# A change to a kernel

A Trainium2 kernel in Tile. Each change is traced through the code before it is run; then its result is given, and at the end why.

## The inputs

From the reference program:

~~~python
D_MODEL = 1024
BATCH = 1
SEQ = 1024
DEPTH = 1
DEC_BATCH = 1
DEC_SEQ = 32
PAST_LEN = 128
CHUNK = 64
SSM_WIDTH = 256
SSM_GROUP = 16
SSM_GROUPS = SSM_WIDTH // SSM_GROUP
SSM_STATE = 64
SGU_WIDTH = 256
SGU_CHUNK = 128
SGU_GROUPS = 4
SGU_GROUP_DIM = SGU_WIDTH // SGU_GROUPS
SB_HEADS = 8
SB_HEAD_DIM = 64
SB_WIDTH = SB_HEADS * SB_HEAD_DIM
SB_BLOCK = 128
N_BRANCH = 3
FFN_HIDDEN = ((8 * D_MODEL + 3 * 256 - 1) // (3 * 256)) * 256
IN_WIDTH = SSM_WIDTH + 2 * SGU_WIDTH + 3 * SB_WIDTH + N_BRANCH * D_MODEL
IN_SPLITS = (SSM_WIDTH,
             SSM_WIDTH + SGU_WIDTH,
             SSM_WIDTH + 2 * SGU_WIDTH,
             SSM_WIDTH + 2 * SGU_WIDTH + SB_WIDTH,
             SSM_WIDTH + 2 * SGU_WIDTH + 2 * SB_WIDTH,
             SSM_WIDTH + 2 * SGU_WIDTH + 3 * SB_WIDTH)
EPS = 1e-6
kernel_name = "hybrid_stream_s5_gmlp_stickbreak_step"
~~~

The reference program's inputs, by name, type and shape:

~~~text
x_prompt: float32 [1, 1024, 1024]
x_sample: float32 [1, 32, 1024]
state_ssm_re: float32 [1, 1, 16, 64]
state_ssm_im: float32 [1, 1, 16, 64]
cache_sb_k: float32 [1, 1, 8, 128, 64]
cache_sb_v: float32 [1, 1, 8, 128, 64]
norm_mix: float32 [1, 1024]
w_in: float32 [1, 1024, 5376]
ssm_a_re: float32 [1, 16, 64]
ssm_a_im: float32 [1, 16, 64]
ssm_b_re: float32 [1, 16, 64, 16]
ssm_b_im: float32 [1, 16, 64, 16]
ssm_c_re: float32 [1, 16, 16, 64]
ssm_c_im: float32 [1, 16, 16, 64]
ssm_d: float32 [1, 256]
ssm_log_dt: float32 [1, 16]
ssm_w_glu: float32 [1, 256, 512]
sgu_norm: float32 [1, 256]
sgu_w: float32 [1, 4, 128, 128]
sgu_b: float32 [1, 4, 128]
w_branch_a: float32 [1, 256, 1024]
w_branch_b: float32 [1, 256, 1024]
w_branch_c: float32 [1, 512, 1024]
w_out: float32 [1, 1024, 1024]
norm_ffn: float32 [1, 1024]
w_gate_up: float32 [1, 1024, 5632]
w_down: float32 [1, 2816, 1024]
norm_final: float32 [1024]
~~~

## The kernel

This version passes the check below. Parts that the changes do not touch are left out, as marked.

~~~python
import math
from contextlib import ExitStack
import concourse.bass as bass
import concourse.tile as tile
from concourse import mybir
from concourse._compat import with_exitstack
from concourse.masks import make_identity
F32 = mybir.dt.float32
F32R = mybir.dt.float32r
BF16 = mybir.dt.bfloat16
I32 = mybir.dt.int32
AF = mybir.ActivationFunctionType
OP = mybir.AluOpType
TP, TS = 1024, 32
T = TP + TS
DM = 1024
KT = DM // 128
NA = 512
NB = T - NA
HALF = (NA, NB)
CHUNKS = ((0, 0, 512, 0), (1, 0, 272, 512), (1, 272, 272, 784))
BLOCKS = tuple((128 * b, 128, b // 4, 128 * (b % 4)) for b in range(8)) + ((1024, 32, 1, 512),)
# ... lines 23 to 25 left out
NP = 134
PI2 = 2.0 * math.pi
def dram_bcast(ap, n, off=0):
    return bass.AP(tensor=ap.tensor, offset=ap.offset + off, ap=[[0, 128], [1, n]])
# ... lines 30 to 37 left out
def trunk_kernel(ctx: ExitStack, tc: tile.TileContext,
# ... lines 39 to 45 left out
    v, g, s, pe, sp = nc.vector, nc.gpsimd, nc.scalar, nc.tensor, nc.sync
    PSUM, DRAM = bass.MemoryType.PSUM, bass.MemoryType.DRAM
    def pool(name, bufs=1, space=None):
        if space is DRAM:
            return tc.tile_pool(name=name, bufs=bufs, space=space)
        if space is not None:
            return tc.tile_pool(name=name, bufs=bufs, space=space, reuse_waits="tile")
        return tc.tile_pool(name=name, bufs=bufs, reuse_waits="tile")
    consts = ctx.enter_context(pool("consts"))
    dram = ctx.enter_context(pool("dram", 1, DRAM))
    rings = []
    hx = ctx.enter_context(pool("hx", 4))
    xp, xs = x_prompt[0], x_sample[0]
    win = w_in[0].rearrange("(k p) c -> p k c", p=128)
    def x_rows(b):
        return xp[128 * b:128 * b + 128] if b < 8 else xs
    q_d = [dram.tile([2, 2, 64, T], F32, name=f"q_d{i}") for i in range(4)]
    k_d = [dram.tile([2, 2, 64, T], F32, name=f"k_d{i}") for i in range(4)]
    v_d = [dram.tile([TP + 1, 128], F32, name=f"v_d{i}") for i in range(4)]
    dv_d = [dram.tile([128, 12, 2, 64], F32, name=f"dv_d{i}") for i in range(NH)]
    vs_d = dram.tile([32, 512], F32, name="vs_d")
    us_d = dram.tile([256, 8, NP], F32, name="us_d")
    ys_d = dram.tile([256, 8, NP], F32, name="ys_d")
    AHEAD = (7, 4)
# ... lines 70 to 76 stand in the diff
    v.tensor_copy(identb, ident)
    maskb = consts.tile([128, 128], BF16, name="maskb")
    v.memset(maskb, 0.0)
    g.affine_select(maskb, maskb, pattern=[[-1, 128]], base=0, channel_multiplier=1,
                    compare_op=OP.is_gt, fill=-1e30)
    def split_weights(src, hi=None, lo=None):
        wh = hi if hi is not None else rings[-1].tile([128, 1024], F32R, name="wh")
        wl = lo if lo is not None else rings[-1].tile([128, 1024], F32R, name="wl")
        raw = rings[-1].tile([128, 1024], F32, name="raw", bufs=2)
# ... lines 86 to 96 left out
    def fm_unit(src, c0):
        return [a.rearrange("p (k c) -> p k c", c=128) for a in split_weights(src[:, :, c0:c0 + 128])]
    def tm_units(src, c0):
        us = [split_weights(src[:, 4 * i:4 * i + 4, c0:c0 + 256]) for i in range(2)]
        return [[a.rearrange("p (k c) -> p k c", c=256) for a in u] for u in us]
    def tm_sample(ps, xt2, us):
        for k in range(KT):
            for e in range(2):
                pe.matmul(ps, xt2[:, k, :], us[k // 4][e][:, k % 4], start=(k == 0 and e == 0), stop=(k == KT - 1 and e == 1))
    def add_pair(dst, ps, tmp):
        s.activation(tmp, ps[32:64], AF.Copy)
        v.tensor_add(dst, ps[0:32], tmp)
    def tm_dense(ps, xt, off, rows, us):
        for k in range(KT):
            mm3(ps, xt[0][:, k, off:off + rows], xt[1][:, k, off:off + rows],
                us[k // 4][0][:, k % 4], us[k // 4][1][:, k % 4], k == 0, k == KT - 1)
    def mm3(ps, ah, al, bh, bl, start, stop):
        pe.matmul(ps, ah, bh, start=start, stop=False)
        pe.matmul(ps, ah, bl, start=False, stop=False)
        pe.matmul(ps, al, bh, start=False, stop=stop)
    def fm_dense(ps, unit, xt, o, n, k0=0, nk=KT):
# ... lines 118 to 124 left out
    def rstd_of(wk, ss, rows, more=EPS):
# ... lines 126 to 133 left out
        for _ in range(3):
# ... lines 135 to 137 left out
    def rms_rstd(wk, src, rows):
        ss = wk.tile([128, 1], F32, name="rs_ss", bufs=2)
# ... lines 140 to 149 stand in the diff
                k = 4 * q + e
                pe.transpose(pt[:, 128 * e:128 * e + rows], dst[:, 128 * k:128 * k + 128], ident[0:rows, 0:rows])
            pv = pt.rearrange("p (a b) -> p a b", b=128)[:, :, 0:rows]
            hi = hl[0][:, 4 * q:4 * q + 4, off:off + rows]
            s.activation(hi, pv, AF.Copy)
            lo = hl[1][:, 4 * q:4 * q + 4, off:off + rows]
            v.tensor_sub(lo, pv, hi.bitcast(F32))
# ... lines 157 to 172 stand in the diff
            return ps1.tile([128, 512], F32, name="p_" + tag, tag=tag)
        early = [True]
        turn_d = [0]
        def ps_dense():
            turn_d[0] += 1
            return ps_tile("av" if early[0] and turn_d[0] % 2 else "d")
        def ps_side():
            return ps_tile("t" if early[0] else "d")
        QS = sam.tile([128, 4, 128], F32, name="QS")
# ... lines 182 to 242 stand in the diff
        unit_next = []
        unit_depth = [1]
        def next_unit(c0):
            assert unit_order[unit_at[0]] == c0
            unit_at[0] += 1
            unit = unit_next.pop(0) if unit_next else fm_unit(win, c0)
# ... lines 249 to 251 left out
        def qk_dense(wk, kk, hp):
# ... lines 253 to 270 left out
            rest = []
            for which in (1, 0):
                unit = next_unit(768 + 512 * which + 128 * hp)
                dst = (q_d, k_d)[which][hp]
                for h, o, n, t0 in CHUNKS:
                    ps = ps_dense()[:, 0:n]
                    for i, c in enumerate(fm_steps(ps, unit, xn[h], o, n)):
                        yield c
                        if i in (3, 7) and rest and not which:
# ... lines 280 to 286 stand in the diff
                        s.activation(full, ps, AF.Copy)
                    v.tensor_sub(qe[:, 1, 0:n], full, qe[:, 0, 0:n].bitcast(F32))
                    for h2 in range(2):
                        sp.dma_start(dst[h2].rearrange("l d t -> d l t")[:, :, t0:t0 + n],
                                     qe[64 * h2:64 * h2 + 64, :, 0:n].bitcast(F32))
                    tc.cur_priority += SOONER
# ... lines 293 to 297 left out
                if which:
                    v.tensor_copy(KS[:, hp, 128:160], k32[:, TP:T])
                    rest = list(range(5))
        def sgu_consts(wk):
            WT = wk.tile([128, 4, 128], F32, name="WT")
            BB = wk.tile([128, 2, 128], F32, name="BB")
            gs = wk.tile([128, 256], F32, name="gs")
            sp.dma_start(gs, dram_bcast(sgu_norm, 256))
            sp.dma_start(WT, sgu_w[0].rearrange("g t s -> t g s"))
            for h2 in range(2):
# ... lines 308 to 314 stand in the diff
            s.activation(WT, pt.rearrange("p (a b) -> p a b", b=128), AF.Copy)
            g.affine_select(WT, WT, pattern=[[0, 4], [1, 128]], base=0, channel_multiplier=-1,
                            compare_op=OP.is_ge, fill=0.0)
            last = wk.tile([128, 1], F32, name="last")
            v.tensor_scalar(last, ident[:, 127:128], -1.0, None, op0=OP.add)
            held = []
            def load_values(i):
                va = vk.tile([128, 12, 64], F32, name="vda")
                vt = vk.tile([128, 12, 2, 64], F32R, name="vdt")
                for r0, tl in enumerate((va, vt[:, :, 0, :].bitcast(F32))):
                    src = v_d[i // 2][r0:r0 + TP, 64 * (i % 2):64 * (i % 2) + 64].rearrange("(b s) c -> s b c", s=128)
# ... lines 326 to 328 left out
            def differences():
                i, va, vt = held.pop()
                hi = vt[:, :, 0, :]
                vb = hi.bitcast(F32)
                v.tensor_sub(va[:, 0:8], va[:, 0:8], vb[:, 0:8])
                v.scalar_tensor_tensor(va[:, 8:12], vb[:, 8:12], last, va[:, 8:12], op0=OP.mult, op1=OP.add)
                s.activation(hi, va, AF.Copy)
# ... lines 336 to 341 stand in the diff
                vb = wk.tile([128, 256], F32, name="vb", bufs=2)
                if b == 8:
                    ps = ps_dense()[0:64, 0:256]
                    tm_sample(ps, xn2, us)
                    add_pair(vb[0:32], ps, wk.tile([32, 256], F32, name="jk", bufs=1))
                    s.activation(vb[0:32], vb[0:32], AF.Copy, accum_out=sm)
# ... lines 348 to 356 left out
                v.scalar_tensor_tensor(VN[0:rows, b], vb[0:rows], r, gs[0:rows], op0=OP.mult, op1=OP.mult)
                if b == 8:
                    sp.dma_start(sgu_v_s[0, 0], VN[0:32, 8])
                fill(1.5)
                if held:
# ... lines 362 to 378 stand in the diff
                    for c in range(4 if q < 2 else 1):
                        for h2 in range(2):
                            gi = 2 * ft + h2
                            if q < 2:
                                pe.matmul(pm[64 * h2:64 * h2 + 64, 128 * c:128 * c + 128],
                                          VN[:, 4 * q + c, 64 * gi:64 * gi + 64], WT[:, gi, :], start=True, stop=True)
                            else:
                                pe.matmul(pm[64 * h2:64 * h2 + 64, 0:32], VN[0:32, 8, 64 * gi:64 * gi + 64],
                                          WT[0:32, gi, 0:32], start=True, stop=True)
                    yt = wk.tile([128, 512], F32, name="yt", bufs=2)
                    if q < 2:
                        v.tensor_add(yt.rearrange("p (a b) -> p a b", b=128), pm.rearrange("p (a b) -> p a b", b=128),
                                     BB[:, ft, None, :].to_broadcast([128, 4, 128]))
# ... lines 392 to 435 stand in the diff
            v.tensor_copy(s0, sm[:, 2:4, :])
            are, aim, ld = [sm[:, n, :] for n in (0, 1, 4)]
            cnt = [5]
            def new():
                cnt[0] += 1
# ... lines 441 to 443 left out
            def exp(dst, src):
# ... lines 445 to 452 left out
                v.tensor_scalar(dst, rr, 1.0 / math.factorial(8), 1.0 / math.factorial(7), op0=OP.mult, op1=OP.add)
                for n in range(6, -1, -1):
# ... lines 455 to 461 stand in the diff
            v.tensor_mul(ang, aim, dt)
            v.tensor_scalar(k, ang, 1.0 / PI2, None, op0=OP.mult)
# ... lines 464 to 466 left out
            src = ang
            for c in (c1, c2, PI2 - c1 - c2):
                v.scalar_tensor_tensor(r, k, -c, src, op0=OP.mult, op1=OP.add)
                src = r
# ... lines 471 to 547 left out
            v.tensor_mul(fr, fr, den)
            v.tensor_mul(fi, ni, are)
# ... lines 550 to 555 stand in the diff
            fb = [a[:, :, None].to_broadcast([128, 8, 16]) for a in (fr, fi)]
            cmul(v, tb[:, 0], tb[:, 1], Br, Bi, braw[:, 0], braw[:, 1], fb[0], fb[1])
            big = pl.tile([128, 2, 8, 8, 16], F32, name="big")
            tg = pl.tile([128, 2, 4, 9, 16], F32, name="tg")
            halves = (slice(0, 4), slice(4, 8))
            for h in halves:
                pb = [a[:, h, 7::-1][:, :, :, None].to_broadcast([128, 4, 8, 16]) for a in (Pr, Pi)]
# ... lines 563 to 570 stand in the diff
                    pt = ps_tile("z")
# ... lines 572 to 583 stand in the diff
                pc = [a[:, h, :, None].to_broadcast([128, 4, 9, 16]) for a in (Pr, Pi)]
                cc = [CT[:, n, h, None, :].to_broadcast([128, 4, 9, 16]) for n in range(2)]
                cmul(v, tg[:, 0], tg[:, 1], CAr[:, h], CAi[:, h], cc[0], cc[1], pc[0], pc[1])
            v.tensor_scalar(CAi, CAi, -1.0, None, op0=OP.mult)
            Bd = pl.tile([128, 2, 8, 32], F32, name="Bd", tag="te")
            g.memset(Bd, 0.0)
            for n, a in enumerate((Br, Bi)):
                for g2 in range(2):
# ... lines 592 to 599 stand in the diff
                pt = ps_tile("z")
                for e in range(4):
                    gp = 4 * q + e
                    o = pt[0:32, 128 * e:128 * e + 128]
                    pe.matmul(o, Bd[:, 0, gp, :], flat(CAr[:, gp, 0:8, :]), start=True, stop=False)
# ... lines 605 to 610 stand in the diff
            eye = pl.tile([32, 16], F32, name="eye")
            v.tensor_add(eye, ident[0:32, 0:16], ident[0:32, 16:32])
            td = pl.tile([32, 8, 16], F32, name="td")
            v.tensor_mul(td, eye[:, None, :].to_broadcast([32, 8, 16]), dc[:, :, None].to_broadcast([32, 8, 16]))
# ... lines 615 to 617 left out
            for j in range(8):
# ... lines 619 to 628 stand in the diff
                for h, o, n, t0 in CHUNKS:
                    ps = ps_dense()[:, 0:n]
                    fm_dense(ps, unit, xn[h], o, n)
                    w = ua.rearrange("p j n -> p n j")
                    n0, pr = t0 // 8, min(n, TP - t0)
                    s.activation(w[:, n0:n0 + pr // 8, :], ps[:, 0:pr].rearrange("p (n j) -> p n j", j=8), AF.Copy)
# ... lines 635 to 641 stand in the diff
                sp.dma_start(U[16 * j:16 * j + 16], us_d.rearrange("(g c) j n -> j c g n", c=16)[j])
            fill(10)
            V = pl.tile([128, 2, 8, NP], F32, name="V", tag="s5b", bufs=4)
            for gp in range(8):
                pv = ps_tile("z")
# ... lines 647 to 688 left out
            for q in range(6):
                py = ps_tile("z")
                h2, h = q % 2, 64 * (q % 2)
                gs = list(range(3 * (q // 2), min(8, 3 * (q // 2) + 3)))
# ... lines 693 to 705 left out
            s.activation(G, G, AF.Sigmoid, scale=2.0 * math.sqrt(2.0 / math.pi))
# ... lines 707 to 713 stand in the diff
            yl = pl.tile([128, 2, 8 * NP], F32R, name="yl", tag="s5b", bufs=4)
            s.activation(yh, yg, AF.Copy)
            v.tensor_sub(yl, yg, yh.bitcast(F32))
            wh, wl = [gw[:, e].rearrange("p (k c) -> p k c", c=512) for e in range(2)]
            n = 2 * NP
            za = pl.tile([128, 2, T], F32, name="za", tag="s5b", bufs=4)
            for c in range(4):
                for m in range(2):
                    pz = []
# ... lines 723 to 729 stand in the diff
                        pz.append(ps)
                    sg = pl.tile([128, 2 * NP], F32, name="sgl", bufs=1)
                    s.activation(sg, pz[1], AF.Sigmoid)
                    p3 = pz[0].rearrange("p (j n) -> p j n", n=NP)
                    s3 = sg.rearrange("p (j n) -> p j n", n=NP)
                    for lo, cnt, base in ((0, 128, 0), (129, 4, TP)):
# ... lines 736 to 743 stand in the diff
                kt = at.tile([128, TP], F32R, name="kst", bufs=3)
                sp.dma_start(kt.bitcast(F32), k_d[hp][h2].rearrange("l d t -> (l d) t")[:, 0:TP])
                return kt
            def load_values(hp, h2):
                vt = at.tile([128, 12, 2, 64], F32R, name="vt", bufs=3)
# ... lines 749 to 755 stand in the diff
            qs = {}
            def load_q(hp, tp, h2):
                q2 = at.tile([128, 2, 256], F32R, name="q2", bufs=3)
                for e in range(2):
                    sp.dma_start(q2[64 * e:64 * e + 64].bitcast(F32),
                                 q_d[hp][h2].rearrange("l d t -> d l t")[:, :, 256 * tp:256 * tp + 256])
                qs[hp, tp, h2] = q2
            def scores(u, tt):
                hp, tp, h2 = u
                kst = heads[hp, h2][0]
                q2 = qs[u]
# ... lines 767 to 770 left out
                om = at.tile([128, 1024], F32, name="om", bufs=4)
                for c0, w in cs:
# ... lines 773 to 780 left out
                    s.activation(om[:, c0:c0 + e], z[:, 0:e], AF.Sigmoid, scale=-0.125)
                rev = om[:, 0:n][:, ::-1]
# ... lines 783 to 788 stand in the diff
                diag = p == tp
                for e in range(4):
                    if diag and e == 0:
                        continue
                    sb, tt = 2 * p + 1 - e // 2, e % 2
# ... lines 794 to 804 stand in the diff
            def apply(u, p, wh, wl):
                hp, tp, h2 = u
                if (hp, tp) not in avs:
                    avs[hp, tp] = ps_tile("av")
                av2 = avs[hp, tp]
                av = av2[:, 256 * h2:256 * h2 + 256]
                vt = heads[hp, h2][1]
                for i in range(2):
                    b = 8 + p if p == tp and i == 0 else 2 * p + 1 - i
                    lhs = vt[:, b].rearrange("p l d -> p (l d)")
# ... lines 815 to 826 stand in the diff
                if i < len(units):
                    hp, tp, h2 = units[i]
                    new = (hp, h2) not in heads
                    if new:
                        heads[hp, h2] = [load_head(hp, h2)]
# ... lines 832 to 867 stand in the diff
            s.activation(KS[:, :, 0:128], pt.rearrange("p (a b) -> p a b", b=128), AF.Copy)
# ... lines 869 to 873 left out
            po = ps_tile("av")
            fill(3)
            for gr in range(2):
                z = ps_tile("z")
                for e in range(4):
# ... lines 879 to 885 stand in the diff
                v.memset(om[:, 160:161], 1.0)
                for e in range(4):
                    for a, fv in ((sg, 0.0), (om, 1.0)):
                        d = a[32 * e:32 * e + 32, 128:160]
                        g.affine_select(d, d, pattern=[[-1, 32]], base=0, channel_multiplier=1,
                                        compare_op=OP.is_gt, fill=fv)
                rev = om[:, 0:160][:, ::-1]
                v.tensor_tensor_scan(rev, rev, rev, 1.0, op0=OP.mult, op1=OP.bypass)
                v.tensor_mul(sg, sg, om[:, 1:161])
                fill(5)
# ... lines 896 to 902 stand in the diff
                for e in range(4):
                    h = 2 * e + gr
# ... lines 905 to 914 stand in the diff
                for h, o, n, t0 in CHUNKS:
                    if h != half:
# ... lines 917 to 923 stand in the diff
        credit = [0.0]
# ... lines 925 to 931 stand in the diff
                    tasks.pop(0)
# ... lines 933 to 967 stand in the diff
    rings.append(ctx.enter_context(pool("ring", 4)))
    late = ctx.enter_context(pool("late", 1))
    hy = ctx.enter_context(pool("hy", 4))
    ps2 = ctx.enter_context(pool("ps2", 6, PSUM))
    hS = late.tile([32, 1024], F32, name="hS")
    mt2 = late.tile([128, 8, 64], F32R, name="mt2")
    gb = late.tile([128, 1024], F32, name="gb", tag="g", bufs=1)
    def ps_any():
        return ps2.tile([128, 512], F32, name="p2", tag="p2")
    H = [None, None]
    def h_rows(b):
        return H[b // 4][:, b % 4, :] if b < 8 else hS
    def load_h(half, after):
        H[half] = hx.tile([128, 4, 1024], F32, name=f"h{half}", tag="hx")
        v.tensor_copy(H[half][:, 0, 0:1], after[:, 0:1])
        sp.dma_start(H[half], xp[NA * half:NA * half + NA].rearrange("(b t) c -> t b c", t=128))
        if half:
            sp.dma_start(hS, xs)
# ... lines 986 to 991 stand in the diff
        def gate(m):
            sig = []
            for br in range(3):
                sg = wk.tile([128, NB], F32, name="sgg", bufs=6)
                sig.append(sg)
# ... lines 997 to 999 left out
                unit = fm_unit(win, 2304 + 1024 * br + 128 * m)
                for o, n in parts:
                    pg = ps_any()[:, 0:n]
                    fm_dense(pg, unit, xn[half], o, n)
                    s.activation(sg[:, o:o + n], pg, AF.Sigmoid)
            return sig
# ... lines 1006 to 1017 stand in the diff
            bu = [a.rearrange("p (k c) -> p k c", c=128) for a in split_weights([wa[:, :, c], wb[:, :, c], wc[:, :, c]])]
            acc = wk.tile([128, NB], F32, name="acc", bufs=2)
            for br, (k0, nk) in enumerate(((0, 2), (2, 2), (4, 4))):
# ... lines 1021 to 1038 left out
    def out_proj(half, mt):
        wo = w_out[0].rearrange("(k p) c -> p k c", p=128)
        for q in range(4):
            us = tm_units(wo, 256 * q)
# ... lines 1043 to 1057 left out
        for b, (t0, rows, h, off) in enumerate(BLOCKS):
# ... lines 1059 to 1074 left out
        sp.dma_start(gfin, bass.AP(tensor=norm_final.tensor, offset=norm_final.offset, ap=[[0, 128], [1, 1024]]))
# ... lines 1076 to 1169 left out
def kernel(**inputs):
# ... lines 1171 to 1176 left out
    for name in _INS:
        a = _np.ascontiguousarray(inputs[name])
        arrays[f"in_{name}_dram"] = a
        args.append(nc.dram_tensor(f"in_{name}_dram", a.shape, mybir.dt.from_np(a.dtype), kind="ExternalInput").ap())
    for i, shape in enumerate(_OUTS):
        args.append(nc.dram_tensor(f"out_{i}_dram", shape, F32, kind="ExternalOutput").ap())
# ... lines 1183 to 1186 left out
~~~

## The check

Each version is built for the chip and then run in the instruction-level simulator with its race detector on. The run must end, and the outputs must be finite and agree with the reference within bounds. A version can fail by a data race, a semaphore race, a deadlock, NaN or inf, wrong values, a read of memory that it has not written, or a refusal by the build. The simulator fills memory that was never written with NaN and refuses most reads of bytes that still belong to an earlier tile. Tile gives a tile its slot at its first write; tiles of one tag take their slots in the order in which the code first writes them, while other ready work may be reordered; a deadlock over slots is found when the kernel is built. The race detector takes semaphore waits and drains, with what follows from them, as order. Queue order serves between TensorE's matmuls and transposes, except in the row-tile case below; on another engine it does not order a compute instruction's write after an earlier compute instruction's read, whatever the distance. It also counts as data races, when nothing orders them, two engines on one PSUM bank and 32-partition quadrant, reads included; two matmuls from different row tiles of one tiling mode into one bank and quadrant; and two Pool instructions in which different Q7 cores both read or both write the same 16 partitions, the cores being counted from each operand's start partition. A wait on an engine's compute instruction covers its earlier compute instructions. Most reads of SBUF or PSUM bytes last written under another tensor's name are refused, padding included.

## Change 1, to the kernel above

~~~diff
--- before.py
+++ after.py
@@ -70,7 +70,7 @@
     SOONER = 1000
     sig_d = [[[dram.tile([128, HALF[h]], F32, name=f"sig_d{h}_{m}_{br}") for br in range(3)] for m in range(AHEAD[h])]
              for h in range(2)]
-    y_d = [[dram.tile([128, HALF[h]], F32, name=f"y_d{k}_{h}") for h in range(2)] for k in range(8)]
+    y_d = [[dram.tile([2, 128, HALF[h]], F32, name=f"y_d{k}_{h}") for h in range(2)] for k in range(8)]
     ident = consts.tile([128, 128], F32, name="ident")
     make_identity(nc, ident)
     identb = consts.tile([128, 128], BF16, name="identb")
@@ -140,10 +140,9 @@
         junk = wk.tile([128, 1024], F32, name="junk", bufs=1)
         s.activation(junk[0:rows], src, AF.Square, scale=1.0 / 32, accum_out=ss[0:rows])
         return rstd_of(wk, ss[0:rows], rows)
-    def norm_scale(wk, src, dst, gb, rows):
+    def norm_T(wk, psp, tag, src, dst, gb, rows, hl, off, pair=None):
         r = rms_rstd(wk, src, rows)
         v.scalar_tensor_tensor(dst, src, r, gb[0:rows], op0=OP.mult, op1=OP.mult)
-    def norm_turn(psp, tag, dst, rows, hl, off, pair=None):
         for q in range(2):
             pt = psp.tile([128, 512], F32, name="ptn", tag=tag, bufs=2)
             for e in range(4):
@@ -157,16 +156,12 @@
             if pair is not None:
                 g.tensor_copy(pair[:, 4 * q:4 * q + 4, 0:32], hi.bitcast(F32))
                 g.tensor_copy(pair[:, 4 * q:4 * q + 4, 32:64], lo.bitcast(F32))
-    def norm_T(wk, psp, tag, src, dst, gb, rows, hl, off, pair=None):
-        norm_scale(wk, src, dst, gb, rows)
-        norm_turn(psp, tag, dst, rows, hl, off, pair)
     def half_tile(p, name, tag, dt=F32R):
         return p.tile([128, 8, NB], dt, name=name, tag=tag)
     xn = [(half_tile(hx, f"xnh{h}", "hx"), half_tile(hx, f"xnl{h}", "hx")) for h in range(2)]
     with ExitStack() as ph1:
-        ph1.enter_context(tc.manual_schedule(engines={mybir.EngineType.PE, mybir.EngineType.DVE}))
         ps1 = ph1.enter_context(pool("ps1", 2, PSUM))
-        rings.append(ph1.enter_context(pool("ring1", 5)))
+        rings.append(ph1.enter_context(pool("ring1", 4)))
         qk = ph1.enter_context(pool("qk", 1))
         sam = ph1.enter_context(pool("sam", 1))
         def ps_tile(tag):
@@ -182,61 +177,46 @@
         KS = sam.tile([128, 4, 160], F32, name="KS")
         xn2 = sam.tile([128, 8, 64], F32R, name="xn2")
         g.memset(QS, 0.0)
-        def first_norm(p0):
-            order = (0, 1, 2, 3, 4, 5, 8, 6, 7)
-            xts, xgs = {}, {}
-            def load(b):
-                rows = BLOCKS[b][1]
-                xts[b] = p0.tile([128, 1024], F32, name="xt", bufs=3)
-                sp.dma_start(xts[b][0:rows], x_rows(b))
-            def scale(b):
-                rows = BLOCKS[b][1]
-                xgs[b] = p0.tile([128, 1024], F32, name="xg", bufs=2)
-                norm_scale(p0, xts.pop(b)[0:rows], xgs[b][0:rows], gmix, rows)
-            def values(b):
+        v_units = []
+        with pool("p0", 1) as p0:
+            gmix = p0.tile([128, 1024], F32, name="gmix")
+            for b in (0, 1, 2, 3, 4, 5, 8, 6, 7):
                 t0, rows, h, off = BLOCKS[b]
-                for hc in range(2):
-                    if b == 8:
-                        ps = ps_dense()[0:64, 0:256]
-                        tm_sample(ps, xn2, us[hc])
-                        vs = p0.tile([32, 256], F32, name="v32", bufs=2)
-                        add_pair(vs, ps, vs)
-                        sp.dma_start(sb_v_s[0, 0, 4 * hc:4 * hc + 4].rearrange("h t d -> t h d"),
-                                     vs.rearrange("t (h d) -> t h d", d=64))
-                        sp.dma_start(vs_d[:, 256 * hc:256 * hc + 256], vs)
-                        continue
-                    ps = ps_dense()[0:rows, 0:256]
-                    tm_dense(ps, xn[h], off, rows, us[hc])
-                    tc.cur_priority -= SOONER
-                    v32 = p0.tile([128, 256], F32, name="v32", bufs=2)
-                    s.activation(v32, ps, AF.Copy)
-                    s.dma_start(sb_v_p[0, 0, 4 * hc:4 * hc + 4, t0:t0 + 128].rearrange("h t d -> t h d"),
-                                v32.rearrange("t (h d) -> t h d", d=64))
-                    for i in range(2):
-                        s.dma_start(v_d[2 * hc + i][1 + t0:129 + t0, :], v32[:, 128 * i:128 * i + 128])
-                    tc.cur_priority += SOONER
-            load(0)
-            gmix = p0.tile([128, 1024], F32, name="gmix")
-            sp.dma_start(gmix, dram_bcast(norm_mix, 1024))
-            us = [tm_units(win, 1792)]
-            load(1)
-            us.append(tm_units(win, 2048))
-            load(2)
-            z = p0.tile([1, 128], F32, name="vz")
-            g.memset(z, 0.0)
+                xt = p0.tile([128, 1024], F32, name="xt", bufs=3)
+                sp.dma_start(xt[0:rows], x_rows(b))
+                if b == 0:
+                    sp.dma_start(gmix, dram_bcast(norm_mix, 1024))
+                if b < 2:
+                    v_units.append(tm_units(win, 1792 + 256 * b))
+                xg = p0.tile([128, 1024], F32, name="xg", bufs=2)
+                norm_T(p0, ps1, "t", xt[0:rows], xg[0:rows], gmix, rows, xn[h], off, xn2 if b == 8 else None)
+        def v_dense(wk):
+            us = v_units
+            z = wk.tile([1, 128], F32, name="vz")
+            v.memset(z, 0.0)
             for i in range(4):
                 sp.dma_start(v_d[i][0:1, :], z)
-            scale(0)
-            for i, b in enumerate(order):
+            for b, hc in [(b, hc) for b in range(6) for hc in range(2)] + [(b, hc) for hc in range(2) for b in (8, 6, 7)]:
                 t0, rows, h, off = BLOCKS[b]
-                if i + 1 < len(order):
-                    scale(order[i + 1])
-                if i + 3 < len(order):
-                    load(order[i + 3])
-                norm_turn(ps1, "t", xgs.pop(b)[0:rows], rows, xn[h], off, xn2 if b == 8 else None)
-                if i:
-                    values(order[i - 1])
-            return lambda: values(order[-1])
+                if b == 8:
+                    ps = ps_dense()[0:64, 0:256]
+                    tm_sample(ps, xn2, us[hc])
+                    vs = wk.tile([32, 256], F32, name="v32", bufs=2)
+                    add_pair(vs, ps, vs)
+                    sp.dma_start(sb_v_s[0, 0, 4 * hc:4 * hc + 4].rearrange("h t d -> t h d"),
+                                 vs.rearrange("t (h d) -> t h d", d=64))
+                    sp.dma_start(vs_d[:, 256 * hc:256 * hc + 256], vs)
+                    continue
+                ps = ps_dense()[0:rows, 0:256]
+                tm_dense(ps, xn[h], off, rows, us[hc])
+                tc.cur_priority -= SOONER
+                v32 = wk.tile([128, 256], F32, name="v32", bufs=2)
+                s.activation(v32, ps, AF.Copy)
+                s.dma_start(sb_v_p[0, 0, 4 * hc:4 * hc + 4, t0:t0 + 128].rearrange("h t d -> t h d"),
+                             v32.rearrange("t (h d) -> t h d", d=64))
+                for i in range(2):
+                    s.dma_start(v_d[2 * hc + i][1 + t0:129 + t0, :], v32[:, 128 * i:128 * i + 128])
+                tc.cur_priority += SOONER
         unit_order = [(768 + 512 * which + 128 * hp) for hp in range(4) for which in (1, 0)]
         unit_order += [2304 + 1024 * br + 128 * m for h in range(2) for m in range(AHEAD[h]) for br in range(3)]
         unit_at = [0]
@@ -280,7 +260,7 @@
                             k_out(rest.pop(0))
                             yield 0.22
                     tc.cur_priority -= SOONER
-                    qe = wk.tile([128, 2, 512], F32R, name="qe", bufs=2)
+                    qe = wk.tile([128, 2, 512], F32R, name="qe", bufs=3)
                     s.activation(qe[:, 0, 0:n], ps, AF.Copy)
                     full = k32[:, t0:t0 + n] if which else ps
                     if which:
@@ -308,7 +288,7 @@
                 sp.dma_start(BB[64 * h2:64 * h2 + 64],
                              bass.AP(tensor=sgu_b.tensor, offset=sgu_b.offset + 128 * h2, ap=[[0, 64], [256, 2], [1, 128]]))
             return WT, BB, gs
-        def sgu(wk, vk, us, WT, BB, gs):
+        def sgu(wk, vk, WT, BB, gs):
             pt = ps_tile("t")
             for i in range(4):
                 pe.transpose(pt[:, 128 * i:128 * i + 128], WT[:, i], ident)
@@ -336,6 +316,7 @@
                 v.tensor_sub(vt[:, :, 1, :], va, hi.bitcast(F32))
                 sp.dma_start(dv_d[i], vt.bitcast(F32))
             VN = wk.tile([128, 9, 256], F32, name="VN")
+            us = tm_units(win, 512)
             for b, (t0, rows, h, off) in enumerate(BLOCKS):
                 st = wk.tile([128, 2], F32, name="st", bufs=2)
                 sm, ss = st[0:rows, 0:1], st[0:rows, 1:2]
@@ -362,17 +343,13 @@
                     differences()
                 if b < 8:
                     load_values(b)
-                if b == 7:
-                    unit = fm_unit(win, 256)
             for ft in range(2):
                 UB = wk.tile([128, T], F32, name="UB", bufs=1)
+                unit = fm_unit(win, 256 + 128 * ft)
                 for h, o, n, t0 in CHUNKS:
                     ps = ps_dense()[:, 0:n]
                     fm_dense(ps, unit, xn[h], o, n)
                     s.activation(UB[:, t0:t0 + n], ps, AF.Copy)
-                    if o + n == HALF[0] and not h:
-                        unit_b = fm_unit(win, 0 if ft else 384)
-                unit = unit_b
                 for q in range(3):
                     w = 512 if q < 2 else 32
                     pm = ps_tile("z")
@@ -392,44 +369,23 @@
                     else:
                         v.tensor_add(yt[:, 0:32], pm[:, 0:32], BB[:, ft, 0:32])
                     v.tensor_mul(yt[:, 0:w], yt[:, 0:w], UB[:, 512 * q:512 * q + w])
+                    yo = wk.tile([128, 2, 512], F32R, name="yo", bufs=2)
+                    s.activation(yo[:, 0, 0:w], yt[:, 0:w], AF.Copy)
+                    v.tensor_sub(yo[:, 1, 0:w], yt[:, 0:w], yo[:, 0, 0:w].bitcast(F32))
+                    d = y_d[2 + ft][min(q, 1)].rearrange("l p t -> p l t")
                     o = 512 if q == 2 else 0
-                    sp.dma_start(y_d[2 + ft][min(q, 1)][:, o:o + w], yt[:, 0:w])
-            return unit
-        pending = []
-        def pump(n):
-            for _ in range(min(n, len(pending))):
-                op, a, k = pending.pop(0)
-                getattr(nc.vector, op)(*a, **k)
-        class Later:
-            now = True
-            def __getattr__(self, op):
-                def put(*a, **k):
-                    pending.append((op, a, k))
-                    if self.now:
-                        pump(len(pending))
-                return put
+                    sp.dma_start(d[:, :, o:o + w], yo[:, :, 0:w].bitcast(F32))
         def s5_setup(pl, keep, out):
-            v = Later()
             rows = pl.tile([128, 128], F32, name="rows")
             rv = lambda a: a.rearrange("(gp g2) p -> gp (g2 p)", g2=2)
             for n, a in enumerate((ssm_a_re[0], ssm_a_im[0], state_ssm_re[0, 0], state_ssm_im[0, 0])):
                 sp.dma_start(rows[8 * n:8 * n + 8, :], rv(a))
             lt = pl.tile([40, 2], F32, name="lt")
             sp.dma_start(lt[32:40, :], ssm_log_dt[0].rearrange("(gp g2) -> gp g2", g2=2))
-            nc.vector.tensor_copy(rows[32:40, :].rearrange("a (g2 p) -> a g2 p", p=64), lt[32:40, :, None].to_broadcast([8, 2, 64]))
-            braw = pl.tile([128, 2, 8, 16], F32, name="braw")
-            for n, b in enumerate((ssm_b_re, ssm_b_im)):
-                sp.dma_start(braw[:, n], bass.AP(tensor=b.tensor, offset=b.offset, ap=[[16, 128], [2048, 8], [1, 16]]))
-            craw = pl.tile([128, 2, 128], F32, name="craw")
-            for n, c in enumerate((ssm_c_re, ssm_c_im)):
-                for g2 in range(2):
-                    sp.dma_start(craw[:, n, 64 * g2:64 * g2 + 64],
-                                 bass.AP(tensor=c.tensor, offset=c.offset + g2 * 1024, ap=[[2048, 8], [64, 16], [1, 64]]))
-            dr = pl.tile([8, 32], F32, name="dr")
-            sp.dma_start(dr, ssm_d[0].rearrange("(gp c) -> gp c", c=32))
-            yield
+            v.tensor_copy(rows[32:40, :].rearrange("a (g2 p) -> a g2 p", p=64), lt[32:40, :, None].to_broadcast([8, 2, 64]))
             pt = ps_tile("z")
             pe.transpose(pt[:, 0:40], rows[0:40, :], ident[0:40, 0:40])
+            yield
             sm = pl.tile([128, 46, 8], F32, name="sm")
             s0 = keep.tile([128, 2, 8], F32, name="s0")
             v.tensor_copy(sm[:, 0:5, :], pt[:, 0:40].rearrange("p (a b) -> p a b", b=8))
@@ -455,7 +411,6 @@
                     v.tensor_mul(dst, dst, rr)
                     v.tensor_scalar(dst, dst, 1.0 / math.factorial(n), None, op0=OP.add)
                 v.tensor_mul(dst, dst, ki)
-            v.now = False
             exp(dt, ld)
             v.tensor_mul(t, are, dt)
             exp(mag, t)
@@ -550,6 +505,9 @@
             v.tensor_mul(t1, nr, aim)
             v.tensor_sub(fi, fi, t1)
             v.tensor_mul(fi, fi, den)
+            braw = pl.tile([128, 2, 8, 16], F32, name="braw")
+            for n, b in enumerate((ssm_b_re, ssm_b_im)):
+                sp.dma_start(braw[:, n], bass.AP(tensor=b.tensor, offset=b.offset, ap=[[16, 128], [2048, 8], [1, 16]]))
             Br = pl.tile([128, 8, 16], F32, name="Br")
             Bi = pl.tile([128, 8, 16], F32, name="Bi")
             tb = pl.tile([128, 2, 8, 16], F32, name="tb")
@@ -563,8 +521,6 @@
                 bb = [a[:, h, None, :].to_broadcast([128, 4, 8, 16]) for a in (Br, Bi)]
                 cmul(v, tg[:, 0, :, 0:8], tg[:, 1, :, 0:8], big[:, 0, h], big[:, 1, h], bb[0], bb[1], pb[0], pb[1])
             yield
-            v.now = True
-            pump(len(pending))
             BT = keep.tile([128, 2, 8, 128], F32, name="BT")
             for n in range(2):
                 for q in range(2):
@@ -572,12 +528,16 @@
                     for e in range(4):
                         pe.transpose(pt[:, 128 * e:128 * e + 128], big[:, n, 4 * q + e].rearrange("p j c -> p (j c)"), ident)
                     s.activation(BT[:, n, 4 * q:4 * q + 4], pt.rearrange("p (a b) -> p a b", b=128), AF.Copy)
+            craw = pl.tile([128, 2, 128], F32, name="craw")
+            for n, c in enumerate((ssm_c_re, ssm_c_im)):
+                for g2 in range(2):
+                    sp.dma_start(craw[:, n, 64 * g2:64 * g2 + 64],
+                                 bass.AP(tensor=c.tensor, offset=c.offset + g2 * 1024, ap=[[2048, 8], [64, 16], [1, 64]]))
             pt = ps_tile("z")
             for n in range(2):
                 pe.transpose(pt[:, 128 * n:128 * n + 128], craw[:, n], ident)
             CT = pl.tile([128, 2, 8, 16], F32, name="CT")
             v.tensor_copy(CT, pt[:, 0:256].rearrange("p (n a b) -> p n a b", n=2, b=16))
-            v.now = False
             CAr = keep.tile([128, 8, 9, 16], F32, name="CAr")
             CAi = keep.tile([128, 8, 9, 16], F32, name="CAi")
             for h in halves:
@@ -592,8 +552,6 @@
                     r = slice(64 * g2, 64 * g2 + 64)
                     v.tensor_copy(Bd[r, n, :, 16 * g2:16 * g2 + 16], a[r])
             yield
-            v.now = True
-            pump(len(pending))
             KK = pl.tile([32, 8, 128], F32, name="KK", tag="tg")
             flat = lambda a: a.rearrange("p j c -> p (j c)")
             for q in range(2):
@@ -605,6 +563,8 @@
                     pe.matmul(o, Bd[:, 1, gp, :], flat(CAi[:, gp, 0:8, :]), start=False, stop=True)
                 s.activation(KK[:, 4 * q:4 * q + 4], pt[0:32].rearrange("p (a b) -> p a b", b=128), AF.Copy)
             dc = pl.tile([32, 8], F32, name="dc")
+            dr = pl.tile([8, 32], F32, name="dr")
+            sp.dma_start(dr, ssm_d[0].rearrange("(gp c) -> gp c", c=32))
             pt = ps_tile("z")
             pe.transpose(pt[0:32, 0:8], dr, ident[0:8, 0:8])
             v.tensor_copy(dc, pt[0:32, 0:8])
@@ -619,10 +579,9 @@
                 for g2 in range(2):
                     sp.dma_start(D[16 * j:16 * j + 16, 8 * g2:8 * g2 + 8, 16 * j:128], KK[16 * g2:16 * g2 + 16, :, 0:128 - 16 * j])
             out.update(Er=Er, Ei=Ei, R8=R8, BT=BT, CAr=CAr, CAi=CAi, D=D, s0r=s0[:, 0, :], s0i=s0[:, 1, :])
-        def ua_dense(wk, unit):
+        def ua_dense(wk):
             for ft in range(2):
-                if not ft:
-                    unit_b = fm_unit(win, 128)
+                unit = fm_unit(win, 128 * ft)
                 ua = wk.tile([128, 8, NP], F32, name="ua", tag="s5b", bufs=4)
                 v.memset(ua[:, :, 128:129], 0.0)
                 v.memset(ua[:, :, 133:134], 0.0)
@@ -635,7 +594,6 @@
                     if pr < n:
                         s.activation(w[:, 129:133, :], ps[:, pr:n].rearrange("p (n j) -> p n j", j=8), AF.Copy)
                 sp.dma_start(us_d[128 * ft:128 * ft + 128], ua)
-                unit = unit_b
         def s5_main(pl, S):
             U = pl.tile([128, 16, NP], F32, name="U", tag="s5b", bufs=4)
             for j in range(8):
@@ -707,7 +665,7 @@
             v.tensor_mul(G, G, Y)
             for j in range(8):
                 sp.dma_start(ys_d.rearrange("(g c) j n -> j c g n", c=16)[j], G[16 * j:16 * j + 16])
-            fill(28)
+            fill(24)
             yg = U.rearrange("p a n -> p (a n)").rearrange("p (k t) -> p k t", k=2)
             sp.dma_start(yg, ys_d.rearrange("(k p) j n -> p k (j n)", p=128))
             yh = pl.tile([128, 2, 8 * NP], F32R, name="yh", tag="s5b", bufs=4)
@@ -723,7 +681,7 @@
                     for e in range(2):
                         ps = ps_tile("t")[:, 0:n]
                         mt = 128 * (m + 2 * e)
-                        fill(0.6)
+                        fill(1.3)
                         for k in range(2):
                             mm3(ps, wh[:, k, mt:mt + 128], wl[:, k, mt:mt + 128],
                                 yh[:, k, n * c:n * c + n], yl[:, k, n * c:n * c + n], k == 0, k == 1)
@@ -736,8 +694,11 @@
                         dst = za[:, m, base:base + 8 * cnt].rearrange("p (n j) -> p j n", j=8)[:, 2 * c:2 * c + 2, :]
                         v.tensor_mul(dst, p3[:, :, lo:lo + cnt], s3[:, :, lo:lo + cnt])
             for m in range(2):
+                yo = pl.tile([128, 2, T], F32R, name="yoa", tag="s5b", bufs=4)
+                s.activation(yo[:, 0], za[:, m], AF.Copy)
+                v.tensor_sub(yo[:, 1], za[:, m], yo[:, 0].bitcast(F32))
                 for h in range(2):
-                    sp.dma_start(y_d[m][h], za[:, m, NA * h:NA * h + HALF[h]])
+                    sp.dma_start(y_d[m][h].rearrange("l p t -> p l t"), yo[:, :, NA * h:NA * h + HALF[h]].bitcast(F32))
         def attention(at):
             cnt = [0]
             def load_head(hp, h2):
@@ -749,7 +710,7 @@
                 sp.dma_start(vt.bitcast(F32), dv_d[2 * hp + h2])
                 return vt
             heads = {}
-            diags = [[at.tile([128, 512], F32R, name=f"wd{i}{e}") for e in range(2)] for i in range(2)]
+            diags = [[at.tile([128, 512], F32R, name=f"wd{i}{e}") for e in range(2)] for i in range(3)]
             for d in diags:
                 for e, a in enumerate(d):
                     g.tensor_scalar(a[:, 0:128], ident, 0.0, 1.0 - e, op0=OP.mult, op1=OP.add)
@@ -783,6 +744,14 @@
                 v.tensor_tensor_scan(rev, rev, rev, 1.0, op0=OP.mult, op1=OP.bypass)
                 return om
             avs = {}
+            late = []
+            def store():
+                (hp, tp, h2), yo, ty = late.pop()
+                v.tensor_sub(yo[:, 1], ty, yo[:, 0].bitcast(F32))
+                o = 256 * (tp % 2)
+                for e in range(2):
+                    sp.dma_start(y_d[4 + hp][tp // 2].rearrange("l p t -> p l t")[64 * e:64 * e + 64, :, o:o + 256],
+                                 yo[:, :, 256 * e:256 * e + 256].bitcast(F32))
             def turn(u, ws, p):
                 tp = u[1]
                 pt = ps_tile("t")
@@ -794,11 +763,11 @@
                     pe.transpose(pt[:, 128 * e:128 * e + 128], ws[tt][:, 128 * sb:128 * sb + 128], ident)
                 lo = 128 if diag else 0
                 if diag:
-                    wh, wl = diags[cnt[0] % 2]
+                    wh, wl = diags[cnt[0] % 3]
                     cnt[0] += 1
                 else:
-                    wh = at.tile([128, 512], F32R, name="wth", bufs=2)
-                    wl = at.tile([128, 512], F32R, name="wtl", bufs=2)
+                    wh = at.tile([128, 512], F32R, name="wth", bufs=3)
+                    wl = at.tile([128, 512], F32R, name="wtl", bufs=3)
                 s.activation(wh[:, lo:512], pt[:, lo:512], AF.Copy)
                 v.tensor_sub(wl[:, lo:512], pt[:, lo:512], wh[:, lo:512].bitcast(F32))
                 return u, p, wh, wl
@@ -815,12 +784,12 @@
                     pe.matmul(av, lhs, wh[:, 256 * i:256 * i + 256], start=(p == 0 and i == 0), stop=False)
                     pe.matmul(av, lhs, wl[:, 256 * i:256 * i + 256], start=False, stop=(p == tp and i == 1))
                 if h2 and p == tp:
-                    ty = at.tile([64, 512], F32, name="yo", bufs=2)
+                    yo = at.tile([64, 2, 512], F32R, name="yo")
+                    ty = yo[:, 1].bitcast(F32)
                     s.activation(ty, av2[64:128], AF.Copy)
                     v.tensor_add(ty, av2[0:64], ty)
-                    o = 256 * (tp % 2)
-                    for e in range(2):
-                        sp.dma_start(y_d[4 + hp][tp // 2][64 * e:64 * e + 64, o:o + 256], ty[:, 256 * e:256 * e + 256])
+                    s.activation(yo[:, 0], ty, AF.Copy)
+                    late.append((u, yo, ty))
             units = [(hp, 3 - tp if hp == 3 else tp, h2) for hp in range(4) for tp in range(4) for h2 in range(2)]
             beside = 2.0
             def ahead(i):
@@ -832,36 +801,44 @@
                     load_q(hp, tp, h2)
                     if new:
                         heads[hp, h2].append(load_values(hp, h2))
-            ck = at.tile([128, 8, 64], F32, name="ck")
             for i in range(2):
                 ahead(i)
-            sp.dma_start(ck, cache_sb_k[0, 0].rearrange("h s d -> s h d"))
             fill(12)
             ws = [scores(units[0], 0), scores(units[0], 1)]
             fill(2)
-            held = None
+            held = []
             for i, u in enumerate(units):
                 ahead(i + 2)
                 nxt = units[i + 1] if i + 1 < len(units) else None
                 wn = []
                 part = beside / (u[1] + 2)
                 for p in range(u[1] + 1):
-                    now = turn(u, ws, p)
+                    held.append(turn(u, ws, p))
                     if nxt and len(wn) < 2:
                         wn.append(scores(nxt, len(wn)))
-                    if held:
-                        apply(*held)
-                    held = now
+                    if late:
+                        store()
+                    if len(held) > 2:
+                        apply(*held.pop(0))
                     fill(part)
                 if nxt and len(wn) < 2:
                     wn.append(scores(nxt, len(wn)))
                 fill(part)
                 qs.pop(u)
                 ws = wn
-            fill(2)
-            apply(*held)
-            sample_attention(at, ck)
-        def sample_attention(wk, ck):
+            for h in held:
+                fill(2)
+                if late:
+                    store()
+                apply(*h)
+            fill(1)
+            if late:
+                store()
+            sample_attention(at)
+        def sample_attention(wk):
+            ck = wk.tile([128, 1024], F32, name="ck", tag="om", bufs=4)[:, 0:512].rearrange("p (h d) -> p h d", d=64)
+            sp.dma_start(ck, cache_sb_k[0, 0].rearrange("h s d -> s h d"))
+            fill(5)
             pt = ps_tile("t")
             for hp in range(4):
                 pe.transpose(pt[:, 128 * hp:128 * hp + 128], ck[:, 2 * hp:2 * hp + 2].rearrange("p a b -> p (a b)"), ident)
@@ -879,7 +856,7 @@
                     hp, r = e, slice(64 * gr, 64 * gr + 64)
                     pe.matmul(z[:, 0:160], QS[r, hp, :], KS[r, hp, :], start=(e == 0), stop=(e == 3))
                 fill(4)
-                sg = wk.tile([128, 160], F32, name="sgs", bufs=1)
+                sg = wk.tile([128, 512], F32, name="sgs", tag="q2", bufs=3)[:, 0:160]
                 om = wk.tile([128, 1024], F32, name="oms", tag="om", bufs=4)[:, 0:161]
                 s.activation(sg, z[:, 0:160], AF.Sigmoid, scale=0.125)
                 s.activation(om[:, 0:160], z[:, 0:160], AF.Sigmoid, scale=-0.125)
@@ -896,7 +873,7 @@
                 pt = ps_tile("t")
                 pe.transpose(pt[:, 0:128], sg[:, 0:128], ident)
                 pe.transpose(pt[0:32, 128:256], sg[:, 128:160], ident)
-                wt = wk.tile([128, 512], F32, name="wts", tag="wtl", bufs=2)
+                wt = wk.tile([128, 512], F32, name="wts", tag="wtl", bufs=3)
                 v.tensor_copy(wt[:, 0:128], pt[:, 0:128])
                 v.tensor_copy(wt[0:32, 128:256], pt[0:32, 128:256])
                 fill(2)
@@ -905,10 +882,12 @@
                     o = po[64 * gr:64 * gr + 64, 32 * e:32 * e + 32]
                     pe.matmul(o, CV[:, h, :], wt[:, 32 * e:32 * e + 32], start=True, stop=False)
                     pe.matmul(o, VS[:, 64 * h:64 * h + 64], wt[0:32, 128 + 32 * e:160 + 32 * e], start=False, stop=True)
-            yo = wk.tile([128, 512], F32, name="yos", tag="yo", bufs=2)[:, 0:128]
-            v.tensor_copy(yo, po[:, 0:128])
+            yo = wk.tile([128, 2, 512], F32R, name="yos", tag="yo")[:, :, 0:128]
+            v.tensor_copy(yo[:, 0], po[:, 0:128])
+            v.tensor_sub(yo[:, 1], po[:, 0:128], yo[:, 0].bitcast(F32))
             for hp in range(4):
-                sp.dma_start(y_d[4 + hp][1][:, 512:544], yo[:, 32 * hp:32 * hp + 32])
+                sp.dma_start(y_d[4 + hp][1].rearrange("l p t -> p l t")[:, :, 512:544],
+                             yo[:, :, 32 * hp:32 * hp + 32].bitcast(F32))
         def gate_ahead(wk, half, m):
             for br in range(3):
                 unit = next_unit(2304 + 1024 * br + 128 * m)
@@ -917,7 +896,7 @@
                         continue
                     ps = ps_dense()[:, 0:n]
                     yield from fm_steps(ps, unit, xn[h], o, n)
-                    sg = wk.tile([128, 512], F32, name="sga", tag="qe", bufs=2)[:, 0:n]
+                    sg = wk.tile([128, 512], F32, name="sga", tag="qe", bufs=3)[:, 0:n]
                     s.activation(sg, ps, AF.Sigmoid)
                     s.dma_start(sig_d[half][m][br][:, o:o + n], sg)
         tasks = []
@@ -925,7 +904,6 @@
         def fill(us):
             credit[0] += us
             while tasks and credit[0] > 0:
-                pump(3)
                 try:
                     credit[0] -= next(tasks[0])
                 except StopIteration:
@@ -933,35 +911,31 @@
         def finish(task):
             while task in tasks:
                 fill(1.0)
-        with pool("p0", 1) as p0:
-            rest = first_norm(p0)
-            rest()
         with pool("s5k", 1) as s5k:
             sgc = sgu_consts(s5k)
-            with pool("s5t", 1) as s5t, pool("kk", 1) as kk:
+            with pool("s5t", 1) as s5t, pool("pv", 1) as pv, pool("kk", 1) as kk:
                 qk_tasks = [qk_dense(qk, kk, hp) for hp in range(4)]
                 tasks.extend(qk_tasks)
                 tasks.extend(gate_ahead(qk, h, m) for h in range(2) for m in range(AHEAD[h]))
                 S = {}
                 setup = s5_setup(s5t, s5k, S)
                 next(setup)
-                fill(7)
+                v_dense(pv)
+                next(setup)
+                finish(qk_tasks[0])
                 next(setup)
                 finish(qk_tasks[1])
-                next(setup)
-                finish(qk_tasks[2])
                 for _ in setup:
                     pass
-                us = tm_units(win, 512)
                 finish(qk_tasks[3])
             with pool("sgu", 1) as sg, pool("vd", 1) as vk:
-                unit = sgu(sg, vk, us, *sgc)
+                sgu(sg, vk, *sgc)
             with pool("s5m", 1) as s5m:
-                ua_dense(s5m, unit)
+                ua_dense(s5m)
                 unit_depth[0] = 3
                 s5_main(s5m, S)
         early[0] = False
-        with pool("at", 1) as at:
+        with pool("at", 1) as at, tc.manual_schedule(engines={mybir.EngineType.PE, mybir.EngineType.DVE}):
             attention(at)
         while tasks:
             fill(1.0)
@@ -986,6 +960,9 @@
     def gates(half, wk):
         yt = [half_tile(hy, f"y{e}_{half}", "hy") for e in range(2)]
         mt = [half_tile(hy, f"m{e}_{half}", "hy") for e in range(2)]
+        for k in range(8):
+            for e in range(2):
+                sp.dma_start(yt[e][:, k, 0:HALF[half]].bitcast(F32), y_d[k][half][e])
         wa, wb, wc = [w[0].rearrange("(k p) c -> p k c", p=128) for w in (w_branch_a, w_branch_b, w_branch_c)]
         n0 = HALF[half]
         parts = [(o, n) for h, o, n, t0 in CHUNKS if h == half]
@@ -1006,12 +983,6 @@
         order = list(range(8))
         order = order[AHEAD[half]:] + order[:AHEAD[half]]
         sig = gate(order[0])
-        for k in range(8):
-            raw = rings[-1].tile([128, 1024], F32, name="raw", bufs=2)[:, 0:n0]
-            sp.dma_start(raw, y_d[k][half])
-            hi, lo = [t[:, k, 0:n0] for t in yt]
-            s.activation(hi, raw, AF.Copy)
-            g.tensor_sub(lo, raw, hi.bitcast(F32))
         for i, m in enumerate(order):
             nxt = gate(order[i + 1]) if i < 7 else None
             c = slice(128 * m, 128 * m + 128)
~~~

### Trace

1. The diff, hunk by hunk.
 - `y_d` grows to `[2, 128, HALF]` in DRAM.
 - `norm_scale` and `norm_turn` are merged into `norm_T`.
 - `manual_schedule` moves from all of `ph1` to `attention`, and `ring1` drops from 5 to 4.
 - `first_norm` becomes a norm loop, with `v_dense` after it in a new pool `pv`.
 - `qe` and `sga` go from 2 to 3 bufs.
 - `sgu` fetches its own weights and writes a hi/lo `yo`.
 - `Later`/`pump` go, and the loads of `braw`, `craw`, `dr` move.
 - `ua_dense` fetches its own units, and `s5_main` writes `yoa` under tag `s5b`.
 - Attention gets 3 diags, 3 `wth`/`wtl`, a queue `held` of depth 2, and `late`/`store`.
 - `ck`, `sgs`, `wts`, `yos` move to shared tags.
 - The main order changes, and `gates` loads `yt` by DMA.

2. Ring slots at the start. `tm_units` makes two `split_weights` each, so `v_units` holds 2 x 2 = 4 `wh` and 4 `wl`, exactly `ring1`'s 4. Does another unit ask for a slot before `v_dense` reads them? Between come `sgu_consts` (no ring tile printed), the first `next(setup)` (one transpose into tag `z`, then `yield`) and `v_dense`, whose body has no `fill`. The first `next_unit` runs in `finish(qk_tasks[0])`, after the last `tm_dense`. Its write waits only on earlier matmuls. The slots suffice.

3. Ring slots in `sgu`. `us` takes 2. Lines 249 to 251 are left out, but `unit_next` and `unit_depth` = 1 point to one current and one prefetched unit: 2 + 2 = 4. `unit = fm_unit(win, 256 + 128 * ft)` follows the loop that last reads `us`, so it waits on earlier matmuls. In `ua_dense` one unit joins those two: 3. With `unit_depth[0] = 3` there are 1 + 3 = 4. A new unit is asked for only after the previous chunk loop has ended in the generator, so no wait points forward.

4. Setup generator. Three yields are left: after the first transpose, after the `cmul` loop, after `Bd`. Calls are `next`, `v_dense`, `next`, `finish(qk_tasks[0])`, `next`, `finish(qk_tasks[1])`, then the `for`. Thus `out.update` runs before `s5_main(s5m, S)`. With `Later` gone, vector instructions are traced directly; `braw`, `craw`, `dr` are each loaded before their first reader. No stale `pending` remains in the printed lines.

5. `v_dense`. `xn` and `xn2` are filled for all nine blocks first. The pair list covers b = 0..5 with both hc, then for each hc b = 8, 6, 7: all 18 combinations. `v_d` row 0 comes from the memset `z`. Writes to rows 1 to 1024 match `v_d[2 * hc + i][1 + t0:129 + t0, :]`, so `load_values` in `sgu` finds every row under the same name.

6. Hi/lo stores. In `sgu`, q = 0 goes to half 0 at 0..511, q = 1 to half 1 at 0..511, q = 2 to half 1 at 512..543; each writes both planes `[128, 2, w]`. In `s5_main` `yoa` is 2 x 1056 x 4 = 8448 bytes, below U's 16 x 134 x 4 = 8576. Four `s5b` slots hold gw, yh, yl, za, `za` having taken that of U, last read when `yl` is made; each `yoa` can take a slot whose matmuls are already traced. Attention writes tp 0,1 into half 0 and 2,3 into half 1; sample columns 512:544 complete half 1. All 8 k are covered, so `y_d[k][half][e]` in `gates` reads only written bytes of shape `[128, HALF]`.

7. Is `yo` safe with one slot? `apply` on a closing turn writes `ty` = plane 1 and `yo[:, 0]`, then appends to `late`. `store` runs before the next `apply`, in the loop and in the tail, so the sole slot's last access is always traced before the next `yo`. The in-place `v.tensor_sub(yo[:, 1], ty, yo[:, 0]...)` reads and writes the same elements at the same indices. `yos` comes after the final `store`.

8. Depth of `held`. At a turn two older entries are pending and a third is made: 3 `wth`, 3 `wtl`, 3 diags. The oldest is applied before the next turn. First trips: after turns 1 and 2 nothing is applied, after turn 3 the first is. A run of tp = 0 turns takes diags 0, 1, 2 and the fourth comes after diag 0's apply. The order closes.

9. `vt` has 3 slots. At i = 7, `ahead(9)` loads the fourth head while two turns of unit 6 still await `apply` on head (0,0). Could that be a cycle? Those applies come at i = 7, p = 0 and 1, and need no datum of unit 9; SP is not among the manual engines. The load waits on them and they wait on nothing of it. Unit 9 applies much later. No cycle.

10. Shared tags at the end. `ck` asks for an `om` slot after the last unit's turns, with `ws` empty; `oms` takes two more. `sgs` fits `q2` at 2048 bytes, all scores being traced. `wts` uses `wtl` with the matching 3.

11. Space. In attention ring gives back 8192, `qe` adds 4096, diags 4096, `wth`/`wtl` 4096, `ck` and `sgs` leave by 2688: +1408 bytes. Printed tiles: `hx` 69632, ring 40960, `qe` 12288, `sam` 6656, `consts` about 1024, `at` 81920 (12288 + 18432 + 12288 + 6144 + 16384 + 12288 + 4096), together 212480. The Trainium skill's SBUF page leaves about 208 KiB, 212992 bytes. Lines 869 to 873, where `CV` and `VS` get their place, are left out, so this is tight and not decidable. In `sgu`, `yo` adds 8192 against net -4096: +4096; its total cannot be formed.

12. Operands. F32R tiles reach the matmul by DMA through `bitcast(F32)`, with planes rounded by ACT or DVE beforehand. PSUM reads in `yos` and `turn` have one PSUM tensor each, as the PSUM page asks of VectorE. `gates` drops its Pool subtraction and nothing reads the removed `raw`.

13. Weighing. Every dataflow and slot question closed on printed lines. The riskiest new access is the one-slot `yo` with its deferred subtraction, closed by `store()` before each `apply`. The remaining doubt is SBUF space. The forecast is a pass.

Verdict before the run: it passes the check (chance of passing: 77 in 100).

### Result

The version passed the check. It also gave the right result on a Trainium2 chip.

## Why change 1 passed

A near version produced NaN or inf:

~~~text
NonfiniteError: y_d7_0_133 has 32768 nan elements, 50%
~~~

From that version to this one:

~~~diff
--- before.py
+++ after.py
@@ -829,7 +829,10 @@
             for h in held:
                 fill(2)
+                if late:
+                    store()
                 apply(*h)
             fill(1)
-            store()
+            if late:
+                store()
             sample_attention(at)
         def sample_attention(wk):
~~~

The place that the near version broke is the draining of `late`. `apply` appends a tile when `h2 and p == tp`, and each `store()` pops one. For `hp == 3` the query pairs run downward, so the last turns are (3,1,1) p=0, (3,1,1) p=1, (3,0,0) p=0 and (3,0,1) p=0, with two turns kept in `held`. In the final trip, `apply` closes (3,1,1) after that trip's `if late: store()`. `held` then contains the (3,0,0) and (3,0,1) turns.

The near version's tail applies both without a store. `late` therefore holds two entries, and its single final `store()` pops the newest, (3,0,1). The (3,1,1) tile is never sent, so columns 256:512 of both planes of `y_d[7][0]` stay unwritten. One plane has 128 x 512 = 65536 elements and the gap 128 x 256 = 32768, which is the message's 50%. Its reader is likely the `yt` load in `gates`; the message names only the buffer.

Here `if late: store()` inside `for h in held:` sends (3,1,1) before `apply(*h)`, and the last `store()` sends (3,0,1). The deciding rule is the check's: memory never written is filled with NaN.

The trace in hindsight. The forecast was right. Step 7 decided it: "`store` runs before the next `apply`, in the loop and in the tail". It argued from the one-slot `yo`; the near run shows the other loss, an entry of `late` that is never sent.

Step 8 is false in "a run of tp = 0 turns takes diags 0, 1, 2 and the fourth": `units` never has more than two consecutive tp = 0 turns. The three diags still suffice, since the oldest turn is applied before the next is made. Step 1 is false in listing `wts` and `yos` among the tiles that move to shared tags: both had the tags `wtl` and `yo` before the change, which alters only the `bufs` of `wts` and the shape, dtype and `bufs` of `yos`; `ck` and `sgs` do move.

Steps 3 and 11 rested partly on left-out lines, so step 13 is false in "Every dataflow and slot question closed on printed lines". The pass settles their open doubts: the ring slots suffice, and attention and `sgu` fit in SBUF.

To carry over. When a store is deferred through a list that gives up one entry per call, run the last trips and the tail by hand, and check that every append gets its own store before the buffer is read.
